# A change to a kernel

A Trainium2 kernel in raw Bass. Each change is traced through the code before it is run; then its result is given, and at the end why.

## The inputs

From the reference program:

~~~python
D_MODEL = 1024
BATCH = 1
SEQ = 256
DEPTH = 2
GRID_W = 64
CTX_LEN = 256
MIX_WIDTH = D_MODEL
A_WIDTH = MIX_WIDTH // 2
B_WIDTH = MIX_WIDTH - A_WIDTH
SHORT_CONV_W = 3
CONFORMER_CONV_W = 31
AB_IN = 3 * A_WIDTH + 2 * B_WIDTH
C_HEAD_DIM = 64
C_V_DIM = 2 * C_HEAD_DIM
C_HEADS = (MIX_WIDTH // 2) // C_V_DIM
C_QK = C_HEADS * 2 * C_HEAD_DIM
C_V = C_HEADS * C_V_DIM
HY_WIDTH = MIX_WIDTH - C_V
CD_IN = 2 * C_QK + C_V + 3 * HY_WIDTH
Q_BLOCK = 128
ROPE_THETA = 10000.0
HY_BANDS = 16
HY_EMB = 2 * HY_BANDS + 1
HY_ORDER = 64
HY_MIN_DECAY = math.log(1e-2) / 1.5
HY_MAX_DECAY = math.log(1e-2) / 0.3
N_EXPERTS = 16
EXPERT_FF = 1024
EC_CAPACITY = 2
NORM_EPS = 1e-6
SUBLN_EPS = 1e-5
NA_HEADS = 8
NA_HEAD_DIM = 64
NA_WIN_ROWS = 8
NA_WIN_COLS = 16
NA_QCOL_BLOCK = NA_WIN_COLS
NA_KCOL_BLOCK = 2 * NA_WIN_COLS
SW_HEADS = 8
SW_KV_HEADS = 2
SW_HEAD_DIM = 64
SW_WINDOW = 128
SW_BLOCK = 128
REL_BUCKETS = 32
REL_MAX_DIST = 128
D_FF = 2816
N_BRANCHES = 2
EPS = 1e-6
NEG = -1e30
def setup_inputs(seed=0):
    out = dict(first_inputs(seed))
    for name, value in second_inputs(seed + 1).items():
        if name != "x":
            out[name + "_2"] = value
    return out
def setup_inputs(seed=0):
    import zlib
    import numpy as np
    out = dict(_drawn_inputs(seed))
    spreads = {}
    factors = {'conv_b_bias': 7.278,
     'ln_b_g': 2.731,
     'ln_b_b': 8.0,
     'g_q': 4.969,
     'g_k': 5.701,
     'lam_q2': 8.0,
     'lam_k2': 6.277,
     'g_subln': 3.351,
     'hf_b1': 3.569,
     'hf_freq': 4.902,
     'hf_b2': 2.731,
     'mix_norm_2': 3.719,
     'b_gate_2': 8.0,
     'na_q_norm_2': 8.0,
     'na_k_norm_2': 8.0,
     'na_rpb_2': 4.141,
     'sw_q_norm_2': 8.0,
     'sw_k_norm_2': 8.0,
     'sw_sink_2': 8.0,
     't5_rel_table_2': 8.0}
    for name, (base, spread) in spreads.items():
        noise = np.random.default_rng([zlib.crc32(name.encode()), seed]).standard_normal(out[name].shape)
        drawn = base * np.exp(spread * noise) if base else spread * noise
        out[name] = jnp.asarray(drawn.astype(out[name].dtype))
    for name, factor in factors.items():
        out[name] = (out[name] * factor).astype(out[name].dtype)
    return out
~~~

## The kernel

This version passes the check below. Parts that the changes do not touch are left out, as marked.

~~~python
import math
import numpy as np
import concourse.bass as bass
from concourse import mybir
F32 = mybir.dt.float32
ACT = mybir.ActivationFunctionType
ALU = mybir.AluOpType
AX = mybir.AxisListType
P = 128
D = 1024
KB = D // P
T = 256
NS = 2
TT = T // P
AW = 512
JB = AW // P
HEADS = 4
NE, CAP = 16, 32
EG = 4
# ... lines 20 to 22 left out
GRID = 64
ROWS = T // GRID
NA_H, SW_H, DH = 8, 8, 64
# ... lines 26 to 29 left out
TWO_PI = 2.0 * math.pi
ROUND = 1.5 * 2.0 ** 23
SLOTS, SLOT = 14, 2048
# ... lines 33 to 35 left out
def columns(*names):
    at, out = 0, {}
    for name, n in names:
        out[name] = (at, n)
        at += n
# ... lines 41 to 54 stand in the diff
    return np.ascontiguousarray(v.reshape(-1, P).T)
def padded(v):
    out = np.zeros((P, v.shape[1]), np.float32)
    out[:v.shape[0]] = v
    return out
def twice(v):
    return np.concatenate([v, v]).reshape(P, 1)
def pack_vectors(a):
# ... lines 63 to 69 stand in the diff
    col["w_router"] = a["w_router"].reshape(2, KB, P, NE).transpose(2, 0, 1, 3).reshape(P, -1)
    return np.ascontiguousarray(np.concatenate([col[n] for n in VEC], axis=1))
def pack_layer_vectors(a):
    lots = []
    for l in range(LAYERS):
        col = {n: blocks(a[n + "_2"][l]) for n in ("ffn1_norm", "mix_norm", "ffn2_norm", "b_gate")}
        col |= {n: twice(a[n + "_2"][l]) for n in ("na_q_norm", "na_k_norm", "sw_q_norm", "sw_k_norm")}
        lots.append(np.concatenate([col[n] for n in LVEC], axis=1))
    return np.ascontiguousarray(np.concatenate(lots, axis=1))
def by_rows(m):
# ... lines 80 to 91 stand in the diff
    bands = np.linspace(1e-4, 15, 16, dtype=f32)
    ang = ((f32(TWO_PI / T) * t)[:, None] * bands[None]).astype(np.float64)
    z = np.concatenate([np.linspace(0.0, 1.0, T)[:, None], np.cos(ang), -np.sin(ang)], axis=1)
    dist = np.abs(t - T // 2) / (T // 2)
    rate = np.abs(np.linspace(math.log(1e-2) / 1.5, math.log(1e-2) / 0.3, AW))
    decay = np.exp(-dist[:, None].astype(np.float64) * rate[None])
# ... lines 98 to 115 stand in the diff
    na = np.where((k % GRID >= start) & (k % GRID < start + 16), 0.0, NEG)
    rel = np.arange(2 * T) - (T - 1)
# ... lines 118 to 129 left out
    def up(self, key=None, steps=1):
        self.n += steps * self.unit
        if key is not None:
            assert key not in self.table, key
            self.table[key] = self.n
        return self.sem, steps * self.unit
    def at(self, key):
        return self.sem, 1 if self.known is None else self.known[key]
    def now(self):
        return self.sem, self.n
# ... lines 140 to 142 left out
    def wait_ge(self, sem, value):
        if value > self.seen.get(sem.name, 0):
            self.seen[sem.name] = value
            self.eng.wait_ge(sem, value)
class Box:
    pass
def chunk_plan(a):
    plan = []
    def add(name, src):
        plan.append((name, src, src.shape[0] // P))
# ... lines 153 to 194 left out
    def ada_section(l, sec):
        for q in range(KB // 2):
            add(("ada_section", l, sec, q), a["w_ada"][l, 2 * P * q:2 * P * (q + 1), D * sec:D * sec + D])
# ... lines 198 to 204 stand in the diff
    experts(1)
    def ffn(l, n):
        gate, up, down = (a[f"ffn{n}_w_{x}_2"][l] for x in ("gate", "up", "down"))
# ... lines 208 to 224 left out
AB_STEPS = (("glu", 0), ("conv", 0), ("glu", 1), ("glu", 2), ("conv", 1), ("glu", 3), ("conv", 2), ("conv", 3))
# ... lines 226 to 234 left out
FIRST_BANK, TURN_BANK = 6, 7
# ... lines 236 to 238 left out
DOWN_PLACE = (2, 3, 0, 1, 2, 3, 0, 1, 0, 2, 3)
# ... lines 240 to 272 left out
        to = out[i:i + n].reshape(P, n, SLOT)
# ... lines 274 to 276 left out
def memory(nc):
    M = Box()
# ... lines 279 to 283 left out
        part = nc.alloc_sbuf_tensor_at(name, [P, n], F32, offset=at)[:, :]
# ... lines 285 to 289 left out
        at = top[0]
        top[0] = -(-(at + 4 * math.prod(shape)) // 32) * 32
        return put(name, at, *shape)
    class Carve:
        def __init__(self, at, end):
            self.at, self.end = at, end
        def __call__(self, name, *shape):
            at = -(-self.at // 8) * 8
            self.at = at + math.prod(shape)
            assert self.at <= self.end, (name, self.at, self.end)
            return put(name, arena + 4 * at, *shape)
    M.ring = [hold(f"ring{s}", 2 * SLOT) for s in range(SLOTS // 2)]
    M.H, M.U = hold("hidden", NS, KB, T), hold("normed", NS, KB, T)
    M.vec, M.kept = hold("vectors", NVEC), hold("kept", NKEPT)
    M.lvec = hold("layer_vectors", LAYERS, NLVEC)
    M.sinks = hold("sinks", LAYERS, SW_H)
    modulation = top[0]
    M.MOD = hold("modulation", 2, 6, KB, NS)
    M.FOLD = hold("folded_gains", 2, 2, KB, NS)
    M.small = hold("small", 256)
    M.cond = M.small.rearrange("p (k m) -> p k m", k=KB)
    M.eps = hold("epsilons", 2)
    arena = top[0]
    assert arena + 4 * ARENA <= nc.sbuf_usable_end
    M.banks = [nc.alloc_psum_tensor(f"bank{b}", [P, 512], F32) for b in range(8)]
# ... lines 315 to 321 stand in the diff
    c = Carve(0, end1)
    M.ada_row, M.ada_turned = c("ada_row", 512), c("ada_turned", 2, 32)
    after_ada = c.at
    ab.sq, ab.SG = c("ab_squares", 2, 512), c("ab_sigmoid", 512)
    low = c.at
    ab.rinv, ab.mean, ab.GI = c("ab_rinv", 512), c("ab_mean", 512), c("ab_gate_in", 512)
# ... lines 328 to 332 left out
    ab.z, ab.turns, ab.arg, ab.hid = c("hf_z", T), c("hf_turns", T), c("hf_arg", T), c("hf_hidden", T)
    ab.fw1, ab.fw2, ab.fw3 = c("hf_w1", 64), c("hf_w2", 64), c("hf_w3", AW)
    ab.sum = c("ab_ln_sum", 512)
    ab.first_sq = ab.Y.rearrange("p (s i) n -> p s i n", s=NS)
    ab.ones = ab.mean[:, 0:P]
    ab.decay = ab.Y[:, JB:JB + TT, :]
    M.moe = []
    for l in range(2):
        m = Box()
        S = NS - l
        m.streams = tuple(range(S))
# ... lines 344 to 346 left out
        m.root, m.rinv = c(f"moe{l}_root", 8), c(f"moe{l}_rinv", 8)
# ... lines 348 to 355 left out
        at = -(-third.at // 8) * 8
# ... lines 357 to 363 left out
        m.AF, m.POS, m.tmp = last(f"moe{l}_affinity", TT, S * NE), last(f"moe{l}_slot", TT, S * NE), last(f"moe{l}_tmp", TT * S, NE)
# ... lines 365 to 370 left out
    chunk = lambda name, at: put(name, arena + 4 * at, SLOT)
    n = end1 - 4 * SLOT - (2 * KB * NE + 2 * NE + 16)
    M.more_ring = {0: [[chunk("ring_filter_freq", end1 + TT * 2 * T), chunk("ring_pads", -(-low // 8) * 8)],
                       [chunk("ring_z", -(-low // 8) * 8 + SLOT), chunk("ring_filter", -(-high // 8) * 8)]],
                   1: [[put("ring_low", arena + 4 * n, 2 * SLOT)], [put("ring_high", arena + 4 * (n + 2 * SLOT), 2 * SLOT)],
                       [put("ring_far", arena + 4 * end1, 2 * SLOT)],
# ... lines 377 to 383 stand in the diff
    cd.PROD, cd.GO, cd.UT = c("cd_product", JB, T), c("cd_gate_out", JB, T), c("cd_product_t", TT, AW)
# ... lines 385 to 391 stand in the diff
            M.U[:, 1].rearrange("p k t -> p (k t)").rearrange("p (b n) -> p b n", b=4)]
    m = M.moe[1]
    M.squares = {"moe0": ab.sq, "moe1": m.SG.rearrange("p (n t) -> p n t", n=2), "cd": cd.sq}
    cd.last_sq = [M.moe[0].SG, cd.sq[:, 1], cd.sq[:, 0]]
    M.squares_sum = {"moe0": ab.SG, "moe1": m.HT.rearrange("p a b -> p (a b)")[:, 0:T], "cd": cd.rinv}
# ... lines 397 to 405 left out
    y.rinv = put("late_rinv", modulation, T)
# ... lines 407 to 415 left out
    heads = y.HID.rearrange("p n t -> p (n t)")
# ... lines 417 to 423 left out
    y.by_token = [spare[:, 1024 * i:1024 * i + 1024].rearrange("p (t f) -> p t f", t=TT) for i in range(2)]
# ... lines 425 to 430 left out
    y.g8, y.stats = [M.small[:, 2 * l:2 * l + 2] for l in range(LAYERS)], M.small[:, 16:16 + 16 * 8]
    y.rinv_t, y.rinv_8 = M.small[:, 144:144 + TT], M.small[:, 146:146 + TT]
    y.head_sums, y.head_roots = ([M.small[:, at + 16 * i:at + 16 * i + 16] for i in range(2)] for at in (160, 192))
# ... lines 434 to 441 left out
CD_FIRST = KB - 3
SHIFT_BANK = (3, 1)
SUM_BANK = (5, 2)
# ... lines 445 to 451 stand in the diff
        return M.vec[:, at:at + n]
    return vec
def kept_of(M, name):
    at, n = KEPT[name]
    return M.kept[:, at:at + n]
def layer_vec_of(M, l):
    def lvec(name, i=0):
        at = LVEC[name][0] + i
# ... lines 460 to 470 left out
def flat(x):
    return x.rearrange("p n t -> p (n t)")
# ... lines 473 to 475 left out
    S = Box()
    S.tensor = Signal(nc, "tensor_done", known)
    S.scalar = Signal(nc, "scalar_done", known)
    S.vector = Signal(nc, "vector_done", known)
    S.pool = Signal(nc, "pool_done", known)
    S.chunk = Signal(nc, "chunk_free", known)
    S.landed = [Signal(nc, f"landed{s}", known, 16) for s in range(SLOTS + 12)]
    S.into = {n: Signal(nc, f"in_{n}", known, 16) for n in
              ("vectors", "kept", "x", "ctx", "filter", "decay", "dft", "middle", "idft", "layers", "late", "sw_bias", "na_bias")}
    S.distance = Signal(nc, "out_distance", known, 16)
    S.sent = Signal(nc, "out_sent", known, 16)
# ... lines 487 to 489 left out
        self.plan, self.S = plan, S
# ... lines 491 to 495 left out
        at = lambda *name: self.index[name] // 2
        come = self.come = [at("expert", 0, 0, 0, 0) + 1, at("expert", 1, 0, 0, 0) + 3]
        go = [at("expert", 0, NE // 2, 0, 0), at("gate", 0, 1, 0)]
        waiting, self.place, self.before = list(range(own)), {}, {}
        last = {}
# ... lines 501 to 512 left out
        at = i % 2
# ... lines 514 to 517 left out
        before = self.before[i // 2]
# ... lines 519 to 522 left out
    def tile(self, name):
        i = self.index[name]
        return self.slots(i, 1)[0][0].rearrange("p (k n) -> p k n", k=self.plan[i][2])
    def arrival(self, i):
        return self.S.landed[2 * self.place[i // 2] + i % 2]
    def landed(self, name):
        i = self.first[self.index[name]]
        return self.arrival(i).at(i)
    def free(self, name, n=1):
        assert self.S.chunk.n + n == self.index[name] + 1, (name, self.S.chunk.n, self.index[name])
        return self.S.chunk.up(name, n)
# ... lines 534 to 536 left out
def sync_program(nc, a, out, M, S, ring):
# ... lines 538 to 549 left out
    for i, n in transfers(ring.plan):
# ... lines 551 to 557 left out
        for piece, (to, chunks) in enumerate(ring.slots(i, n)):
            last = piece == len(ring.slots(i, n)) - 1
# ... lines 560 to 563 left out
    for p in range(KB // 2):
# ... lines 565 to 567 left out
        nc.sync.dma_start(rows, M.late.h0[:, 4 * half:4 * half + 4, P * t:P * t + P]).then_inc(*S.sent.up("out" if p == KB // 2 - 1 else None))
# ... lines 569 to 571 left out
def tensor_program(nc, M, S, ring):
# ... lines 573 to 579 stand in the diff
    def turn(o, x):
        return nc.tensor.transpose(o, x, ident[0:x.shape[0], 0:x.shape[0]])
    def ada_columns(c):
# ... lines 583 to 586 left out
        for h in range(2):
            pe.wait_ge(*ring.landed(("ada_columns", h, c)))
# ... lines 589 to 601 left out
        tiles = [ring.tile(("ada", l, pair, h, q)) for h in range(2)]
# ... lines 603 to 626 left out
    def section_turn(sec):
        _, (b, at), row, _ = section_of(M, sec)
        pe.wait_ge(*A.at(("section_row", sec)))
        for c in range(2):
            ins = turn(bank[b][:, at + P * c:at + P * c + P], row[:, P * c:P * c + P])
        ins.then_inc(*done.up(("section_turn", sec)))
# ... lines 633 to 737 left out
        def product(b, tile, half, ks=range(KB)):
# ... lines 739 to 920 left out
        last = NE // EG - 1
# ... lines 922 to 979 left out
    def mixer_cd():
        cd = M.cd
# ... lines 982 to 986 left out
        square_sums_of(cd.last_sq[2], NS, 0, True).then_inc(*done.up(("cd", "sum")))
        section_part(4, 2)
# ... lines 989 to 1051 stand in the diff
            i = CONVS.index((c, n))
            tile = ring.tile(name)
            pe.wait_ge(*ring.landed(name))
            pe.wait_ge(*(V.at(("v", 0, i)) if i < 2 else A.at(("conv",) + CONVS[i - 2])))
            for half in range(2):
                for k in range(KB):
# ... lines 1058 to 1066 stand in the diff
            pe.wait_ge(*V.at(("probs", h, qt)))
# ... lines 1068 to 1079 stand in the diff
                ins = mm(bank[5][:, 0:T], cd.V[:, kb, P * h:P * h + P], cd.PT[:, kb, :], kb == 0, kb == 3)
            ins.then_inc(*done.up(("values", h)))
        def sub_sum(h):
            pe.wait_ge(*A.at(("sub_square", h)))
            mm(bank[5][:, T:2 * T], ones, cd.Y[:, h, :], True, True).then_inc(*done.up(("sub_sum", h)))
        def product_turned():
            pe.wait_ge(*V.at(("product", 1, 1)))
            pe.wait_ge(*A.at(("exp", HEADS - 1, 3)))
# ... lines 1088 to 1096 left out
        def back_in_time(blk):
            pe.wait_ge(*V.at("filtered"))
            pe.wait_ge(*I["idft"].at("all"))
            if blk in (0, 3):
                pe.wait_ge(*A.at(("conv",) + CONVS[4 if blk == 0 else 5]))
# ... lines 1102 to 1117 stand in the diff
        short_conv(0, 1)
# ... lines 1119 to 1163 left out
        def group(tag, c, squares, between=None, after_x=None, after_z=None, after_w=None):
# ... lines 1165 to 1241 left out
        def ffn(n, squares, between=None):
# ... lines 1243 to 1318 left out
        def heads_turned(r):
            def turn_heads(c):
                what = MIX_GROUPS[c][0]
                pe.wait_ge(*V.at(("head_normed", l, what, r)))
                if r:
                    pe.wait_ge(*A.at(("head", l, what, 0)))
                else:
                    pe.wait_ge(*A.at(("head", l, MIX_GROUPS[c - 1][0], 1) if c else ("mix", l, "root")))
                for j in range(2):
                    for t in range(TT):
                        f = T * r + P * j
                        ins = turn(bank[TURN_BANK][:, T * j + P * t:T * j + P * t + P], y.by_token[c % 2][:, t, f:f + P])
                ins.then_inc(*done.up(("head_turned", l, what, r)))
            return turn_heads
# ... lines 1333 to 1450 left out
def scalar_program(nc, a, M, S, ring):
    act = Engine(nc.scalar)
    done, V, TE, I = S.scalar, S.vector, S.tensor, S.into
    vec, bank = vec_of(M), M.banks
    H, U = M.H, M.U
    MAIN, SUB = M.eps[:, 0:1], M.eps[:, 1:2]
    def load(name, dst, src, key=None):
        nc.scalar.dma_start(dst, src).then_inc(*I[name].up(key))
# ... lines 1459 to 1466 stand in the diff
    def ada_row(l, pair):
        act.wait_ge(*S.chunk.at(("ada", l, pair, 1, KB // 2 - 1)))
        nc.scalar.copy(M.ada_row, bank[ADA_BANKS[l, pair][0]][:, :]).then_inc(*done.up(("ada_row", l, pair)))
    def ada_turned(l, pair):
        act.wait_ge(*TE.at(("ada_turn", l, pair)))
        if 3 * l + pair >= 2:
            act.wait_ge(*V.at(("ada",) + divmod(3 * l + pair - 2, 3)))
        nc.scalar.copy(turned_of(M, l, pair), bank[ADA_BANKS[l, pair][1]][:, :].rearrange("p (c j m) -> p c j m", c=4, j=4)[:, :, :, 0:NS]).then_inc(*done.up(("ada_turned", l, pair)))
    def section_row(sec):
        act.wait_ge(*S.chunk.at(("ada_section", 1, sec, KB // 2 - 1)))
        b, _, row, _ = section_of(M, sec)
        nc.scalar.copy(row, bank[b][:, 0:2 * P]).then_inc(*done.up(("section_row", sec)))
    def section_turned(sec):
        act.wait_ge(*TE.at(("section_turn", sec)))
        _, (b, at), _, turned = section_of(M, sec)
        nc.scalar.copy(turned.rearrange("p (c j s) -> p c j s", c=2, j=4),
                       bank[b][:, at:at + 2 * P].rearrange("p (c j m) -> p c j m", c=2, j=4)[:, :, :, 0:NS]).then_inc(*done.up(("section_turned", sec)))
# ... lines 1484 to 1492 left out
    def mixer_ab():
# ... lines 1494 to 1511 left out
        for c in range(KB // 2):
# ... lines 1513 to 1515 left out
            nc.scalar.copy(turned[:, c], bank[7][:, P * c:P * c + P].rearrange("p (j m) -> p j m", j=4)[:, :, 0:NS]).then_inc(*done.up(("ada_column_turned", c)))
            act.wait_ge(*V.at(("fold_columns", c)))
            for k in (2 * c, 2 * c + 1):
                act.wait_ge(*V.at(("ab", "scaled", k, 1)))
                nc.scalar.activation(U[:, 1, k, :], U[:, 1, k, :], ACT.Identity, bias=M.MOD[:, 0, 0, k, 1:2],
                                     scale=M.FOLD[:, 0, 0, k, 1:2]).then_inc(*done.up(("ab", "normed", k)))
        e = EARLY["decay"][0], EARLY["dft"][0]
        load("filter", ab.fw1[0:33, :], a["hf_w1"][0])
        load("filter", ab.fw2[0:64, :], a["hf_w2"][0])
        load("filter", ab.fw3[0:64, :], a["hf_w3"][0])
# ... lines 1526 to 1533 stand in the diff
        for n, (kind, j) in enumerate(AB_STEPS):
# ... lines 1535 to 1563 left out
        to = M.squares[tag][:, k % 2] if k else M.squares_sum[tag]
# ... lines 1565 to 1567 left out
        before = k - 3 if own else k - 2
# ... lines 1569 to 1643 left out
    def mixer_cd():
        cd = M.cd
# ... lines 1646 to 1648 left out
        act.wait_ge(*TE.at(("cd", "sum")))
# ... lines 1650 to 1677 stand in the diff
            i = CONVS.index((c, n))
            act.wait_ge(*S.chunk.at(("in_cd", conv_chunk(c, n))))
            act.wait_ge(*V.at(("conv",) + CONVS[i - 1] if i else "pad_zero"))
            nc.scalar.copy(cd.pad[:, :, 1:T + 1], bank[6 + i % 2][:, :].rearrange("p (c t) -> p c t", c=2)).then_inc(*done.up(("conv", c, n)))
        def scores(h):
            for b in range(4):
                act.wait_ge(*V.at(("score_max", h, b)))
                nc.scalar.activation(cd.E[h % 2][:, b, :], bank[b][:, :], ACT.Exp, bias=cd.stats[:, h % 2, b, 0:1],
                                     accum_out=cd.stats[:, h % 2, b, 1:2]).then_inc(*done.up(("exp", h, b)))
# ... lines 1687 to 1693 stand in the diff
            nc.scalar.activation(cd.Y[:, h, :], bank[5][:, 0:T], ACT.Square).then_inc(*done.up(("sub_square", h)))
# ... lines 1695 to 1697 left out
        def product_turned():
            for t in range(TT):
                act.wait_ge(*TE.at(("product_t", t)))
                nc.scalar.copy(cd.UT[:, t, :], bank[t][:, :]).then_inc(*done.up(("product_t", t)))
# ... lines 1702 to 1778 left out
        gain = {"qa": y.g8[l][:, 0:1], "ka": layer_vec_of(M, l)("na_k_norm"), "qs": y.g8[l][:, 1:2], "ks": layer_vec_of(M, l)("sw_k_norm")}
        def head_squares(sums, to, x, first):
            for h in range(x.shape[1] // DH):
                part = slice(DH * h, DH * h + DH)
                ins = nc.scalar.activation(to[:, part], x[:, part], ACT.Square, accum_out=sums[:, first + h:first + h + 1])
                ins.then_inc(*done.up())
# ... lines 1785 to 1896 left out
def vector_program(nc, M, S, ring):
    dve = Engine(nc.vector)
    done, A, TE, I = S.vector, S.scalar, S.tensor, S.into
    v = nc.vector
# ... lines 1901 to 1908 stand in the diff
        dve.wait_ge(*A.at(key))
        v.reciprocal(x, x).then_inc(*done.up(name))
        dve.wait_ge(*done.now())
    def ada(l, pair):
# ... lines 1913 to 1919 left out
    def section(sec):
# ... lines 1921 to 1923 left out
        to = M.MOD[:, 1, sec].rearrange("p (j c) s -> p j c s", c=2)
        v.tensor_tensor(to, turned, bias, ALU.add).then_inc(*done.up(("ada", 1, 2) if sec == 4 else ("ada_late",)))
# ... lines 1926 to 1933 left out
        x, turns, hi = ab.arg[0:64, :], ab.turns[0:64, :], 6.28125
# ... lines 1935 to 2088 left out
        rinv = m.rinv[:, 0:TT * S_]
# ... lines 2090 to 2095 left out
        by_token = m.tmp.rearrange("p (t s) e -> p t (s e)", t=TT)
# ... lines 2097 to 2108 left out
        src, dst, spare = bank[5][:, 0:T], m.W1, m.W0
# ... lines 2110 to 2207 left out
    def mixer_cd():
        cd = M.cd
        for n in (1, 2):
            dve.wait_ge(*A.at(("cd", "square", CD_FIRST + n)))
# ... lines 2212 to 2218 stand in the diff
        v.reciprocal(cd.tinv, cd.root).then_inc(*done.up())
        dve.wait_ge(*done.now())
        inverse = cd.tinv.rearrange("p (t s o) -> p s t o", s=NS, o=1).broadcast_to([P, NS, TT, P])
        ident = kept_of(M, "ident").rearrange("p (s t c) -> p s t c", s=1, t=1).broadcast_to([P, NS, TT, P])
        v.tensor_tensor(cd.diag.rearrange("p (s t) c -> p s t c", s=NS), ident, inverse, ALU.mult).then_inc(*done.up(("cd", "diagonal")))
        dve.wait_ge(*TE.at(("cd", "rinv")))
        scaled("cd", 1, 0, (0, 1), bank[5][:, :])
        dve.wait_ge(*TE.at("lambda_sums"))
        v.tensor_copy(cd.lam[:, 2:4], bank[7][:, 0:2]).then_inc(*done.up("lambda_copied"))
        section(4)
# ... lines 2229 to 2248 stand in the diff
            for half in range(2):
                blk = first // P + 2 * c + half
                o = cd.gated[:, T * half:T * half + T] if dst is None else dst[:, 2 * c + half, :]
                v.tensor_scalar(o, cd.pad[:, half, 0:T], vec("conv_d", blk), None, ALU.mult).then_inc(*done.up())
# ... lines 2253 to 2259 left out
                    v.tensor_tensor(cd.PROD[:, 2 * c + half, :], cd.PROD[:, 2 * c + half, :], o, ALU.mult).then_inc(*done.up(("product", c, half)))
# ... lines 2261 to 2295 left out
        def back_in_time(blk):
            y = cd.Y[:, HEADS + blk, :]
            dve.wait_ge(*TE.at(("hyena", blk)))
            v.scalar_tensor_tensor(out=y, in0=cd.PROD[:, blk, :], scalar=vec("hf_bias", blk), in1=bank[TIME_BANK[blk]][:, 0:T], op0=ALU.mult,
# ... lines 2300 to 2330 stand in the diff
        sub_norm(0)
        probs(2)
# ... lines 2333 to 2347 left out
    def gained(l, name, ks):
# ... lines 2349 to 2351 left out
        at = LVEC[name + "_norm"][0]
        gain = M.lvec[:, l, at + ks[0]:at + ks[-1] + 1].rearrange("p (k o) -> p k o", o=1).broadcast_to([P, len(ks), T])
        v.tensor_tensor(U[:, 0, ks[0]:ks[-1] + 1, :], M.late.h0[:, ks[0]:ks[-1] + 1, :], gain, ALU.mult).then_inc(*done.up((name, l, "gained", ks[-1])))
    def quarter_gained(l, name, half, t):
        at = LVEC[name + "_norm"][0] + 4 * half
        gain = M.lvec[:, l, at:at + 4].rearrange("p (k o) -> p k o", o=1).broadcast_to([P, 4, P])
        part = lambda x: x[:, 4 * half:4 * half + 4, P * t:P * t + P]
# ... lines 2359 to 2386 left out
        def weights_summed(tag, c, which=range(4)):
# ... lines 2388 to 2501 left out
            def add(to, x, what, key=None):
                w = product_of(what)
                dve.wait_ge(*done.now())
                v.tensor_tensor(to, x, w, ALU.add).then_inc(*done.up(key))
# ... lines 2506 to 2651 left out
def pool_program(nc, a, M, S, ring):
    pool = Engine(nc.gpsimd)
    done, V, A, TE, I = S.pool, S.vector, S.scalar, S.tensor, S.into
    y = M.late
    def squares_added(tag, n=KB - 1):
        to = M.squares_sum[tag]
# ... lines 2658 to 2665 left out
        gate, up, tw = ring.tile(names[0]), ring.tile(names[1]), y.TW[0]
# ... lines 2667 to 2692 left out
    for l in range(LAYERS):
# ... lines 2694 to 2698 left out
        for t in range(TT):
            for h in range(0, NA_H, 2):
                mask = y.NA_MASK[:, t, :].rearrange("p (o k) -> p o k", o=1).broadcast_to([P, 2, T])
                part = y.NA_BIAS[:, h:h + 2, t, :]
# ... lines 2703 to 2706 left out
    M, S = memory(nc), signals(nc, known)
    ring = Ring(plan, M, S)
# ... lines 2709 to 2716 left out
def lay_out(inputs):
    given = {n: np.asarray(v) for n, v in inputs.items()}
# ... lines 2719 to 2721 left out
    out["x_t"] = np.ascontiguousarray(by_rows(given["x"][0].T))
# ... lines 2723 to 2729 stand in the diff
    from concourse import bacc
# ... lines 2731 to 2742 left out
~~~

## The check

Each version is built for the chip and then run in the instruction-level simulator with its race detector on. The run must end, and the outputs must be finite and agree with the reference within bounds. A version can fail by a data race, a semaphore race, a deadlock, NaN or inf, wrong values, a read of memory that it has not written, or a refusal by the build. The simulator fills memory that was never written with NaN and refuses most reads of bytes that still belong to an earlier tile.

## Change 1, to the kernel above

~~~diff
--- before.py
+++ after.py
@@ -41,14 +41,16 @@
     return out, at
 VEC, NVEC = columns(("c", KB), ("c_ctx", KB), ("b_ada", 2 * 6 * KB), ("g_mix", 2 * KB), ("g_ffn", 2 * KB),
                     ("conv_a", TAPS_A * JB), ("conv_b", TAPS_B * JB), ("conv_b_bias", JB), ("ln_b_g", JB),
-                    ("ln_b_b", JB), ("g_q", 1), ("g_k", 1), ("lam_q1", 1), ("lam_q2", 1), ("lam_k1", 1),
+                    ("ln_b_b", JB), ("g_k", 1), ("lam_q1", 1), ("lam_q2", 1), ("lam_k1", 1),
                     ("lam_k2", 1), ("g_subln", 1), ("conv_d", 3 * 3 * JB), ("hf_bias", JB), ("hf_b1", 1),
                     ("hf_freq", 1), ("hf_b2", 1), ("w_router", 2 * KB * NE))
 LVEC, NLVEC = columns(("ffn1_norm", KB), ("mix_norm", KB), ("ffn2_norm", KB), ("b_gate", 2 * KB),
                       ("na_q_norm", 1), ("na_k_norm", 1), ("sw_q_norm", 1), ("sw_k_norm", 1))
-KEPT, NKEPT = columns(("ident", P), ("ones", P), ("halves", P), ("rope_swap", P), ("slot_no", CAP))
+KEPT, NKEPT = columns(("ident", P), ("ones", P), ("slot_no", CAP))
 EARLY, NEARLY = columns(("z", T), ("decay", TT * AW), ("dft", TT * 2 * T))
-MIDDLE, NMIDDLE = columns(("cos", T), ("sin", T), ("idft", 4 * T))
+MIDDLE, NMIDDLE = columns(("rope", 2 * TT * DH), ("gains", 4 * DH), ("idft", 4 * T))
+PAIRED = [32 * q + 16 * a + f for a in range(2) for q in range(2) for f in range(16)]
+PARTNER = PAIRED[32:] + PAIRED[:32]
 LATE, NLATE = columns(("na_mask", TT * T), ("bucket", 2 * T), ("table", SW_H))
 RELS = 33
 def blocks(v):
@@ -63,7 +65,7 @@
     col = {"c": blocks(a["c"]), "c_ctx": blocks(a["c_ctx"]), "b_ada": blocks(a["b_ada"]),
            "g_mix": blocks(a["g_mix"]), "g_ffn": blocks(a["g_ffn"]), "conv_a": blocks(a["conv_a"]),
            "conv_b": blocks(a["conv_b"]), "conv_b_bias": blocks(a["conv_b_bias"]), "ln_b_g": blocks(a["ln_b_g"]),
-           "ln_b_b": blocks(a["ln_b_b"]), "g_q": twice(a["g_q"][0]), "g_k": twice(a["g_k"][0]),
+           "ln_b_b": blocks(a["ln_b_b"]), "g_k": twice(a["g_k"][0][PAIRED]),
            "g_subln": blocks(a["g_subln"]), "conv_d": blocks(a["conv_d"]), "hf_bias": blocks(a["hf_bias"])}
     for n in ("lam_q1", "lam_q2", "lam_k1", "lam_k2", "hf_b1", "hf_freq", "hf_b2"):
         col[n] = padded(a[n][0].reshape(-1, 1))
@@ -80,12 +82,8 @@
     n = m.shape[0] // P
     return m.reshape(n, P, -1).transpose(1, 0, 2).reshape(P, -1)
 def kept_constants():
-    halves = np.kron(np.eye(2), np.ones((DH, DH)))
-    swap = np.zeros((P, P))
-    for f in range(P):
-        swap[f ^ 16, f] = 1.0
     slot_no = np.tile(np.arange(1, CAP + 1), (P, 1))
-    return np.concatenate([np.eye(P), np.ones((P, P)), halves, swap, slot_no], axis=1).astype(np.float32)
+    return np.concatenate([np.eye(P), np.ones((P, P)), slot_no], axis=1).astype(np.float32)
 def early_constants():
     f32 = np.float32
     t = np.arange(T, dtype=f32)
@@ -98,18 +96,19 @@
     ph = np.pi * np.outer(np.arange(T), np.arange(T) + 0.5) / T
     dft = np.concatenate([np.cos(ph), -np.sin(ph)], axis=1)
     return np.concatenate([padded(z.T), by_rows(decay), by_rows(dft)], axis=1).astype(f32)
-def middle_constants():
+def middle_constants(g_q, g_k):
     f32 = np.float32
     inv = (f32(10000.0) ** (-np.arange(16, dtype=f32) / f32(16))).astype(f32)
     tok = np.arange(T)
     row, col = (tok // GRID).astype(f32), (tok % GRID).astype(f32)
-    f = np.arange(P) % DH
-    ang = np.where((f < 32)[:, None], row[None], col[None]).astype(f32) * inv[f % 16][:, None]
+    f = np.array(PAIRED)
+    ang = np.where((f < 32)[None], row[:, None], col[:, None]).astype(f32) * inv[f % 16][None]
     ang = ang.astype(f32).astype(np.float64)
-    cos, sin = np.cos(ang), np.sin(ang) * np.where((f % 32 < 16), -1.0, 1.0)[:, None]
+    cos, sin = np.cos(ang), np.sin(ang) * np.where((f % 32 < 16), -1.0, 1.0)[None]
+    gains = np.tile(np.concatenate([g_q[PAIRED], g_q[PARTNER], g_k[PAIRED], g_k[PARTNER]]), (P, 1))
     ph = np.pi * np.outer(np.arange(T) + 0.5, np.arange(T) + T // 2) / T
     idft = np.concatenate([np.cos(ph), -np.sin(ph)], axis=0) / T
-    return np.concatenate([cos, sin, by_rows(idft)], axis=1).astype(f32)
+    return np.concatenate([by_rows(cos), by_rows(sin), gains, by_rows(idft)], axis=1).astype(f32)
 def late_constants(table):
     q, k = np.arange(T)[:, None], np.arange(T)[None]
     start = np.clip(q % GRID - 8, 0, GRID - 16)
@@ -198,7 +197,8 @@
     experts(0)
     ada_section(1, 4)
     for c0 in (512, 768, 0, 256, 1024, 1280, *(conv_chunk(*x) for x in CONVS)):
-        add(("in_cd", c0), a["w_in_cd"][0][:, c0:c0 + 256])
+        w = a["w_in_cd"][0][:, c0:c0 + 256]
+        add(("in_cd", c0), w.reshape(D, -1, DH)[:, :, PAIRED].reshape(D, -1) if c0 < 1024 else w)
     for c in range(KB // 2):
         add(("out_cd", c), a["w_out_cd"][0][:, 256 * c:256 * c + 256])
     ada_section(1, 5)
@@ -315,7 +315,7 @@
     end1 = ARENA - NMIDDLE - 2048 - TT * 2 * T
     far = Carve(end1, ARENA)
     M.dft, M.HF = far("dft", TT, 2 * T), far("filter_freq", 4, AW)
-    M.COS, M.SIN = far("cos", T), far("sin", T)
+    M.rope, M.gains = far("rope", 2, TT * DH), far("rope_gains", 4, DH)
     at = far.at
     M.idft, M.htok = far("idft", 4, T), Carve(at, ARENA)("hf_taps", TT, AW)
     ab = M.ab = Box()
@@ -377,7 +377,10 @@
                        [M.H[:, 1].rearrange("p k t -> p (k t)"), M.U[:, 1].rearrange("p k t -> p (k t)")]]}
     cd = M.cd = Box()
     c = Carve(0, end1)
-    cd.var_q, cd.var_k = c("cd_var_q", HEADS, T), c("cd_var_k", HEADS, NS * T)
+    cd.by_token, cd.rotated = c("cd_by_token", 4, 512), c("cd_rotated", 512)
+    cd.turns = {"q": c("cd_rotation_q", 2, TT * DH), "k": M.rope}
+    cd.head_sums, cd.head_roots = c("cd_head_sums", 6, 8), c("cd_head_roots", 6, 8)
+    c = Carve(KB * T + 2 * TT * TT * P, end1)
     again = Carve(0, c.at)
     cd.Y, cd.PT = again("cd_y", KB, T), again("cd_probs_t", 2 * TT, TT * P)
     cd.Q, cd.K, cd.V = c("cd_q", HEADS, T), c("cd_k", HEADS, NS * T), c("cd_v", NS * TT, HEADS * P)
@@ -385,7 +388,7 @@
     cd.sq, cd.rinv = c("cd_squares", 2, 512), c("cd_rinv", 512)
     cd.pad, cd.gated = c("cd_pad", 2, T + 2), cd.UT[:, 0, :]
     cd.t1, cd.t2 = cd.sq[:, 0, :], cd.sq[:, 1, :]
-    cd.stats, cd.lam, cd.gq8, cd.gsub = c("cd_stats", 2, 4, 4), c("cd_lam", 4), c("cd_gq", 1), c("cd_gsub", 1)
+    cd.stats, cd.lam, cd.gsub = c("cd_stats", 2, 4, 4), c("cd_lam", 4), c("cd_gsub", 1)
     cd.root, cd.tinv = c("cd_root", NS * TT), c("cd_token_rinv", NS * TT)
     cd.diag = cd.rinv.rearrange("p (c t) -> p c t", c=NS * TT)
     cd.E = [M.H[:, 1].rearrange("p k t -> p (k t)").rearrange("p (b n) -> p b n", b=4),
@@ -445,7 +448,8 @@
 ADA_BANKS = {(l, pair): (6, 7) for l, pair in ((0, 1), (0, 2), (1, 0))} | {(1, 1): (3, 4)}
 SPECTRUM_BANK = {0: 2, 2: 3, 1: 0, 3: 1}
 TIME_BANK = (6, 0, 1, 7)
-SWAP_BANK = {"k": (6, 7, 6, 7), "q": (6, 7, 4, 5)}
+HEAD_TILES = (("k", 0, 0), ("k", 0, 1), ("k", 1, 0), ("k", 1, 1), ("q", 0, 0), ("q", 0, 1))
+CD_VALUES_BANK = {(1, 0): 0, (1, 1): 1, (0, 0): 6, (0, 1): 7}
 def vec_of(M):
     def vec(name, i=0, n=1):
         at = VEC[name][0] + i
@@ -573,7 +577,7 @@
     pe = Engine(nc.tensor)
     done, V, A, I = S.tensor, S.vector, S.scalar, S.into
     vec, bank = vec_of(M), M.banks
-    ident, ones, halves, swap = (kept_of(M, n) for n in ("ident", "ones", "halves", "rope_swap"))
+    ident, ones = (kept_of(M, n) for n in ("ident", "ones"))
     U = M.U
     def mm(o, lhsT, rhs, start, stop):
         return nc.tensor.matmul(o, lhsT, rhs, start=start, stop=stop, skip_group_check=True)
@@ -989,63 +993,49 @@
         section_part(4, 3)
         pe.wait_ge(*V.at(("cd", "diagonal")))
         mm(bank[5][:, :], ones, flat(cd.diag), True, True).then_inc(*done.up(("cd", "rinv")))
-        def project_head(what, h, c0, x, n):
-            name = ("in_cd", c0 + 256 * (h // 2))
-            tile = ring.tile(name)
-            pe.wait_ge(*ring.landed(name))
-            for k in range(KB):
-                pe.wait_ge(*A.at(("cd", "normed", k, NS - 1)))
-                ins = mm(bank[h][:, 0:n], tile[:, k, P * (h % 2):P * (h % 2) + P], x(k), k == 0, k == KB - 1)
-            ins.then_inc(*(ring.free(name) if h % 2 else done.up((what, "product", h))))
-        def norm_head(what, h, n):
-            b = 4 + h % 2
-            if what == "q" or h >= 2:
-                pe.wait_ge(*A.at((what, "root", h - 2) if h >= 2 else ("k", "root", h + 2)))
-            pe.wait_ge(*A.at((what, "square", h)))
-            mm(bank[b][:, 0:n], halves, cd.sq[:, h % 2, 0:n], True, True).then_inc(*done.up((what, "sum", h)))
-        def rope_k(h):
-            pe.wait_ge(*V.at(("k", "normed", h)))
-            if h:
-                pe.wait_ge(*V.at("lambda_copied" if h == 1 else ("k", "sines", h - 2)))
-            mm(bank[SWAP_BANK["k"][h]][:, 0:T], swap, cd.K[:, h, 0:T], True, True).then_inc(*done.up(("k", "swapped", h)))
-        def rope_q(h):
-            pe.wait_ge(*V.at(("q", "normed", h)))
-            pe.wait_ge(*(A.at(("q", "root", h)) if h >= 2 else V.at(("k", "sines", h + 2))))
-            mm(bank[SWAP_BANK["q"][h]][:, 0:T], swap, cd.Q[:, h, :], True, True).then_inc(*done.up(("q", "swapped", h)))
-        for h in range(HEADS):
-            if h == 3:
-                pe.wait_ge(*A.at(("section_turned", 4)))
-            project_head("k", h, 512, lambda k: U[:, :, k, :], 512)
-            if h == 0:
-                section_turn(4)
-                pe.wait_ge(*V.at("lambda_products"))
-                mm(bank[7][:, 0:2], ones, cd.lam[:, 0:2], True, True).then_inc(*done.up("lambda_sums"))
-            if h >= 1:
-                norm_head("k", h - 1, 512)
-            if h >= 2:
-                rope_k(h - 2)
-        for h in range(HEADS):
-            pe.wait_ge(*A.at(("k", "square", h)))
-            project_head("q", h, 0, lambda k: U[:, 0, k, :], T)
-            if h == 0:
-                norm_head("k", 3, 512)
-            else:
-                norm_head("q", h - 1, T)
-                if h < 3:
-                    rope_k(h + 1)
-                else:
-                    rope_q(0)
-        def values_in(s, t, between=None):
-            b = 6 + t
-            pe.wait_ge(*V.at(("q", "sines", t) if s else ("v", 1, t)))
-            names = [("in_cd", 1024), ("in_cd", 1280)]
+        def by_token(b, names, s, t, between=None):
             for c, name in enumerate(names):
+                tile = ring.tile(name)
                 pe.wait_ge(*ring.landed(name))
                 for k in range(KB):
-                    ins = mm(bank[b][:, 256 * c:256 * c + 256], U[:, s, k, P * t:P * t + P], ring.tile(name)[:, k, :],
-                             k == 0, k == KB - 1)
+                    pe.wait_ge(*A.at(("cd", "normed", k, s)))
+                    ins = mm(bank[b][:, 256 * c:256 * c + 256], U[:, s, k, P * t:P * t + P], tile[:, k, :], k == 0, k == KB - 1)
                 if c == 0 and between:
                     between()
+            return ins
+        def heads(i):
+            what, s, t = HEAD_TILES[i]
+            names = [("in_cd", c0) for c0 in ((512, 768) if what == "k" else (0, 256))]
+            last = i in (3, 5)
+            by_token(i, names, s, t).then_inc(*(ring.free(names[1], 2) if last else done.up(("heads", i))))
+        def heads_turned(i):
+            pe.wait_ge(*V.at(("heads", i)))
+            if i >= 2:
+                pe.wait_ge(*A.at(("heads_turned", i - 2)))
+            elif i == 1:
+                pe.wait_ge(*V.at("lambda_copied"))
+            for h in range(HEADS):
+                ins = turn(bank[6 + i % 2][:, P * h:P * h + P], cd.by_token[:, i % 4, P * h:P * h + P])
+            ins.then_inc(*done.up(("heads_turned", i)))
+        heads(0)
+        section_turn(4)
+        pe.wait_ge(*V.at("lambda_products"))
+        mm(bank[7][:, 0:2], ones, cd.lam[:, 0:2], True, True).then_inc(*done.up("lambda_sums"))
+        heads(1)
+        pe.wait_ge(*A.at(("section_row", 4)))
+        heads(2)
+        pe.wait_ge(*A.at(("section_turned", 4)))
+        heads(3)
+        heads(4)
+        heads_turned(0)
+        heads_turned(1)
+        heads(5)
+        heads_turned(2)
+        heads_turned(3)
+        def values_in(s, t, between=None):
+            pe.wait_ge(*(V.at(("heads", t)) if s else A.at(("heads_turned", 4 + t))))
+            names = [("in_cd", 1024), ("in_cd", 1280)]
+            ins = by_token(CD_VALUES_BANK[s, t], names, s, t, between)
             ins.then_inc(*(ring.free(names[1], 2) if (s, t) == (0, TT - 1) else done.up(("v", s, t))))
         def short_conv(c, n):
             name = ("in_cd", conv_chunk(c, n))
@@ -1058,9 +1048,9 @@
                     ins = mm(bank[6 + i % 2][:, T * half:T * half + T], tile[:, k, P * half:P * half + P], U[:, 0, k, :], k == 0, k == KB - 1)
             ins.then_inc(*ring.free(name))
         def scores(h):
-            pe.wait_ge(*V.at(("q", "roped", h)))
+            pe.wait_ge(*A.at(("heads_turned", 5)))
             for b in range(4):
-                pe.wait_ge(*(A.at(("exp", h - 1, b)) if h else A.at(("q", "square", b))))
+                pe.wait_ge(*(A.at(("exp", h - 1, b)) if h else V.at(("v", 1, b) if b < 2 else ("heads", b))))
                 p0 = 64 * (b % 2)
                 mm(bank[b][:, :], cd.Q[p0:p0 + 64, h, P * (b // 2):P * (b // 2) + P], cd.K[p0:p0 + 64, h, :], True, True).then_inc(*done.up(("scores", h, b)))
         def turned(h, qt):
@@ -1068,12 +1058,12 @@
             if qt or h:
                 pe.wait_ge(*A.at(("turned", h, 0) if qt else ("turned", h - 1, 1)))
             else:
-                pe.wait_ge(*V.at(("q", "sines", 2)))
+                pe.wait_ge(*V.at(("heads", 4)))
             for kb in range(4):
                 ins = turn(bank[4][:, P * kb:P * kb + P], cd.E[h % 2][:, 2 * qt, P * kb:P * kb + P])
             ins.then_inc(*done.up(("turned", h, qt)))
         def values(h):
-            pe.wait_ge(*V.at(("attended", h - 1) if h else ("q", "sines", 3)))
+            pe.wait_ge(*V.at(("attended", h - 1) if h else ("heads", 5)))
             pe.wait_ge(*V.at(("v", 0, TT - 1)))
             pe.wait_ge(*A.at(("turned", h, 1)))
             for kb in range(4):
@@ -1102,16 +1092,15 @@
             for f in range(4):
                 ins = mm(bank[TIME_BANK[blk]][:, 0:T], M.HF[:, f, P * blk:P * blk + P], M.idft[:, f, :], f == 0, f == 3)
             ins.then_inc(*done.up(("hyena", blk)))
-        values_in(1, 0, lambda: norm_head("q", 3, T))
-        rope_q(1)
+        values_in(1, 0)
+        heads_turned(4)
+        values_in(1, 1, lambda: heads_turned(5))
         scores(0)
-        rope_q(2)
-        values_in(1, 1, lambda: rope_q(3))
+        values_in(0, 0)
         turned(0, 0)
-        values_in(0, 0)
+        values_in(0, 1)
         scores(1)
         turned(0, 1)
-        values_in(0, 1)
         short_conv(0, 0)
         values(0)
         turned(1, 0)
@@ -1459,8 +1448,8 @@
     def root(key, o, total, scale, eps):
         nc.scalar.activation(o, total, ACT.Sqrt, bias=eps, scale=scale).then_inc(*done.up(key))
     def shifted(tag, l, n, streams):
-        for k in range(KB):
-            for s in streams:
+        for s in streams:
+            for k in range(KB):
                 act.wait_ge(*V.at((tag, "scaled", k, s)))
                 nc.scalar.activation(U[:, s, k, :], U[:, s, k, :], ACT.Identity,
                                      bias=M.MOD[:, l, 3 * n, k, s:s + 1]).then_inc(*done.up((tag, "normed", k, s)))
@@ -1526,8 +1515,8 @@
         load("filter", ab.z, a["early"][:, 0:e[0]], "all")
         load("decay", flat(ab.decay), a["early"][:, e[0]:e[1]], "all")
         load("dft", flat(M.dft), a["early"][:, e[1]:], "all")
-        load("middle", M.COS, a["middle"][:, 0:T])
-        load("middle", M.SIN, a["middle"][:, T:2 * T], "all")
+        load("middle", flat(M.rope), a["middle"][:, 0:T])
+        load("middle", flat(M.gains), a["middle"][:, T:2 * T], "all")
         load("layers", M.lvec.rearrange("p l n -> p (l n)"), a["layer_vectors"])
         load("layers", M.sinks.rearrange("p l n -> p (l n)"),
              bass.AP(tensor=a["sw_sink_2"].tensor, offset=0, ap=[[0, P], [1, LAYERS * SW_H]]), "all")
@@ -1650,28 +1639,35 @@
         root(("cd", "root"), cd.root, bank[0][:, 0:NS * TT], 1.0 / D, MAIN)
         shifted("cd", 1, 0, (0, 1))
         section_row(4)
-        def copy_head(what, h, dst, n):
-            act.wait_ge(*(S.chunk.at(("in_cd", (512 if what == "k" else 0) + 256 * (h // 2))) if h % 2 else TE.at((what, "product", h))))
-            nc.scalar.copy(dst[:, h, :], bank[h][:, 0:n]).then_inc(*done.up((what, "copied", h)))
-        def norm_head(what, h, n, var):
-            if h >= 2 or what == "q":
-                act.wait_ge(*TE.at((what, "sum", h - 2) if h >= 2 else ("k", "sum", 2 + h)))
-            nc.scalar.activation(cd.sq[:, h % 2, 0:n], bank[h][:, 0:n], ACT.Square).then_inc(*done.up((what, "square", h)))
-            act.wait_ge(*TE.at((what, "sum", h)))
-            root((what, "root", h), var[:, h, :], bank[4 + h % 2][:, 0:n], 1.0 / DH, MAIN)
-        for h in range(HEADS):
-            if h:
-                norm_head("k", h - 1, 512, cd.var_k)
-            copy_head("k", h, cd.K, 512)
-            if h == 0:
-                section_turned(4)
-        norm_head("k", 3, 512, cd.var_k)
-        act.wait_ge(*V.at(("ada", 1, 2)))
-        for h in range(HEADS):
-            if h:
-                norm_head("q", h - 1, T, cd.var_q)
-            copy_head("q", h, cd.Q, T)
-        norm_head("q", 3, T, cd.var_q)
+        section_turned(4)
+        def head_squares(i):
+            act.wait_ge(*(S.chunk.at(("in_cd", 768 if i == 3 else 256)) if i in (3, 5) else TE.at(("heads", i))))
+            if i >= 4:
+                act.wait_ge(*TE.at(("heads_turned", i - 4)))
+            for h in range(2 * HEADS):
+                part = slice(DH * h, DH * h + DH)
+                nc.scalar.activation(cd.by_token[:, i % 4, part], bank[i][:, part], ACT.Square,
+                                     accum_out=cd.head_sums[:, i, h:h + 1]).then_inc(*done.up())
+            act.wait_ge(*done.now())
+            root(("head_root", i), cd.head_roots[:, i, :], cd.head_sums[:, i, :], 1.0 / DH, MAIN)
+        def heads_out(i):
+            what, s, t = HEAD_TILES[i]
+            act.wait_ge(*TE.at(("heads_turned", i)))
+            to = cd.Q[:, :, P * t:P * t + P] if what == "q" else cd.K[:, :, T * s + P * t:T * s + P * t + P]
+            got = bank[6 + i % 2][:, :].rearrange("p (h t) -> p h t", h=HEADS)
+            key = done.up(("heads_turned", i))
+            if s:
+                nc.scalar.activation(to, got, ACT.Identity, scale=vec("g_k")).then_inc(*key)
+            else:
+                nc.scalar.copy(to, got).then_inc(*key)
+        for i in range(4):
+            head_squares(i)
+        heads_out(0)
+        head_squares(4)
+        heads_out(1)
+        head_squares(5)
+        for i in range(2, 6):
+            heads_out(i)
         act.wait_ge(*V.at("lambda_copied"))
         nc.scalar.activation(cd.lam[:, 2:4], cd.lam[:, 2:4], ACT.Exp).then_inc(*done.up("lambda"))
         def short_conv(c, n):
@@ -1687,7 +1683,7 @@
         def turned(h, qt):
             act.wait_ge(*TE.at(("turned", h, qt)))
             if h == 0:
-                act.wait_ge(*V.at(("q", "roped", HEADS - 1)))
+                act.wait_ge(*V.at(("heads", 5)))
             nc.scalar.copy(cd.PT[:, :, P * qt:P * qt + P], bank[4][:, :].rearrange("p (k q) -> p k q", k=4)).then_inc(*done.up(("turned", h, qt)))
         def values(h):
             act.wait_ge(*TE.at(("values", h)))
@@ -1901,8 +1897,8 @@
     vec, bank = vec_of(M), M.banks
     H, U = M.H, M.U
     def scaled(tag, l, n, streams, rinv):
-        for k in range(KB):
-            for i, s in enumerate(streams):
+        for i, s in enumerate(streams):
+            for k in range(KB):
                 v.scalar_tensor_tensor(out=U[:, s, k, :], in0=H[:, s, k, :], scalar=M.FOLD[:, l, n, k, s:s + 1],
                                        in1=rinv[:, i * T:i * T + T], op0=ALU.mult, op1=ALU.mult).then_inc(*done.up((tag, "scaled", k, s)))
     def invert(key, x, name=None):
@@ -2212,7 +2208,13 @@
             dve.wait_ge(*done.now())
             v.tensor_tensor(cd.last_sq[n], cd.last_sq[n - 1], cd.last_sq[n], ALU.add).then_inc(*done.up(("cd", "squares") if n == 2 else None))
         v.tensor_tensor(cd.lam[:, 0:2], vec("lam_q1", 0, 2), vec("lam_k1", 0, 2), ALU.mult).then_inc(*done.up("lambda_products"))
-        v.tensor_scalar(cd.gq8, vec("g_q"), DH ** -0.5, None, ALU.mult).then_inc(*done.up())
+        dve.wait_ge(*I["middle"].at("all"))
+        for what, at, scale in (("q", 0, DH ** -0.5), ("k", 2, 1.0)):
+            for n in range(2):
+                gain = M.gains[:, at + n, :].rearrange("p (o f) -> p o f", o=1).broadcast_to([P, TT, DH])
+                to, x = (z[:, n, :].rearrange("p (t f) -> p t f", t=TT) for z in (cd.turns[what], M.rope))
+                v.scalar_tensor_tensor(out=to, in0=x, scalar=scale, in1=gain, op0=ALU.mult, op1=ALU.mult).then_inc(*done.up())
+            dve.wait_ge(*done.now())
         v.tensor_scalar(cd.gsub, vec("g_subln"), 1.0 - LAM_INIT, None, ALU.mult).then_inc(*done.up("gains"))
         v.memset(cd.pad, 0.0).then_inc(*done.up("pad_zero"))
         dve.wait_ge(*A.at(("cd", "root")))
@@ -2229,20 +2231,29 @@
         fold(1, 1)
         dve.wait_ge(*done.now())
         router_weights(1)
-        dve.wait_ge(*I["middle"].at("all"))
-        def norm_head(what, x, h, n, var, gain):
-            invert((what, "root", h), var[:, h, :])
-            v.scalar_tensor_tensor(out=x[:, h, :], in0=x[:, h, :], scalar=gain, in1=var[:, h, :], op0=ALU.mult, op1=ALU.mult).then_inc(*done.up((what, "normed", h)))
-        def rope_head(what, x, h):
-            tmp = cd.rinv[:, T * (h % 2):T * (h % 2) + T]
-            dve.wait_ge(*TE.at((what, "swapped", h)))
-            v.tensor_tensor(tmp, bank[SWAP_BANK[what][h]][:, 0:T], M.SIN, ALU.mult).then_inc(*done.up((what, "sines", h)))
-            v.tensor_tensor(x[:, h, 0:T], x[:, h, 0:T], M.COS, ALU.mult).then_inc(*done.up())
+        def heads(i):
+            what, s, t = HEAD_TILES[i]
+            x, rotated = cd.by_token[:, i % 4, :], (cd.rotated, cd.rinv)[i % 2]
+            invert(("head_root", i), cd.head_roots[:, i, :])
+            by_head = lambda z: z.rearrange("p (h f) -> p h f", f=DH)
+            inv = cd.head_roots[:, i, :].rearrange("p (h o) -> p h o", o=1).broadcast_to([P, 2 * HEADS, DH])
+            ins = v.tensor_tensor(by_head(x), by_head(bank[i][:, :]), inv, ALU.mult)
+            if s:
+                ins.then_inc(*done.up(("heads", i)))
+                return
+            ins.then_inc(*done.up())
+            halves = lambda z: z.rearrange("p (h a f) -> p h a f", a=2, f=DH // 2)
+            cos, sin = (cd.turns[what][:, n, DH * t:DH * t + DH].rearrange("p (o a f) -> p o a f", o=1, a=2).broadcast_to(
+                [P, 2 * HEADS, 2, DH // 2]) for n in range(2))
             dve.wait_ge(*done.now())
-            v.tensor_tensor(x[:, h, 0:T], x[:, h, 0:T], tmp, ALU.add).then_inc(*done.up((what, "roped", h)))
+            v.tensor_tensor(halves(rotated), halves(x)[:, :, ::-1, :], sin, ALU.mult).then_inc(*done.up())
+            dve.wait_ge(*done.now())
+            v.tensor_tensor(halves(x), halves(x), cos, ALU.mult).then_inc(*done.up())
+            dve.wait_ge(*done.now())
+            v.tensor_tensor(x, x, rotated, ALU.add).then_inc(*done.up(("heads", i)))
         def values_in(s, t):
             dve.wait_ge(*(S.chunk.at(("in_cd", 1280)) if (s, t) == (0, TT - 1) else TE.at(("v", s, t))))
-            v.tensor_copy(cd.V[:, 2 * s + t, :], bank[6 + t][:, :]).then_inc(*done.up(("v", s, t)))
+            v.tensor_copy(cd.V[:, 2 * s + t, :], bank[CD_VALUES_BANK[s, t]][:, :]).then_inc(*done.up(("v", s, t)))
         def short_conv(c, n):
             first, dst = ((512, cd.PROD), (1024, None), (0, cd.GO))[n]
             dve.wait_ge(*A.at(("conv", c, n)))
@@ -2300,31 +2311,19 @@
                                    op1=ALU.add).then_inc(*done.up(("hyena", blk)))
             dve.wait_ge(*done.now())
             v.tensor_tensor(y, y, cd.GO[:, blk, :], ALU.mult).then_inc(*done.up(("hyena_gated", blk)))
-        gk = vec("g_k")
-        norm_head("k", cd.K, 0, 512, cd.var_k, gk)
-        for h in range(1, HEADS):
-            norm_head("k", cd.K, h, 512, cd.var_k, gk)
-            rope_head("k", cd.K, h - 1)
-        norm_head("q", cd.Q, 0, T, cd.var_q, cd.gq8)
-        rope_head("k", cd.K, 3)
-        norm_head("q", cd.Q, 1, T, cd.var_q, cd.gq8)
-        rope_head("q", cd.Q, 0)
-        norm_head("q", cd.Q, 2, T, cd.var_q, cd.gq8)
-        norm_head("q", cd.Q, 3, T, cd.var_q, cd.gq8)
-        rope_head("q", cd.Q, 1)
+        for i in range(len(HEAD_TILES)):
+            heads(i)
         values_in(1, 0)
+        values_in(1, 1)
         scores(0)
-        rope_head("q", cd.Q, 2)
-        rope_head("q", cd.Q, 3)
         dve.wait_ge(*A.at("lambda"))
         v.scalar_tensor_tensor(out=cd.lam[:, 0:1], in0=cd.lam[:, 2:3], scalar=LAM_INIT, in1=cd.lam[:, 3:4], op0=ALU.add,
                                op1=ALU.subtract).then_inc(*done.up("lambda"))
         probs(0)
-        values_in(1, 1)
         values_in(0, 0)
+        values_in(0, 1)
         scores(1)
         probs(1)
-        values_in(0, 1)
         short_conv(0, 0)
         short_conv(0, 1)
         scores(2)
@@ -2723,7 +2722,7 @@
     out["ctx_t"] = np.ascontiguousarray(by_rows(given["ctx"][0].T))
     out["vectors"] = pack_vectors(given)
     out["layer_vectors"] = pack_layer_vectors(given)
-    out["kept"], out["early"], out["middle"], out["late"] = (kept_constants(), early_constants(), middle_constants(),
+    out["kept"], out["early"], out["middle"], out["late"] = (kept_constants(), early_constants(), middle_constants(given["g_q"][0], given["g_k"][0]),
                                                             late_constants(given["t5_rel_table_2"]))
     return out, plan
 def kernel(**inputs):
~~~

### Trace

1. The hunks, in order:
- Columns: `g_q` leaves `VEC`; `halves` and `rope_swap` leave `KEPT`; `MIDDLE` becomes rope, gains, idft; `PAIRED` and `PARTNER` are new.
- Packing: `g_k` is permuted; `kept_constants` loses two matrices; `middle_constants` makes token-major cos and sin, plus gains.
- `chunk_plan`: w_in_cd columns below 1024 are permuted within each 64.
- Memory: `M.rope` and `M.gains` replace `COS` and `SIN`. `by_token`, `rotated`, `turns`, `head_sums` and `head_roots` replace `var_q` and `var_k`. `gq8` goes.
- Tables: `HEAD_TILES` and `CD_VALUES_BANK` replace `SWAP_BANK`.
- Tensor: token-major `heads(i)` in bank i, transposes in banks 6 and 7, values in banks 0, 1, 6, 7; new waits in `scores`, `turned`, `values`; new issue order.
- Scalar: `shifted` loops streams outermost; `middle` loads are renamed; `section_turned(4)` moves; `head_squares` and `heads_out` are new; the wait on `("ada", 1, 2)` goes.
- Vector: `scaled` loops streams outermost; gain products, `heads(i)` and values banks are new.
- `lay_out` passes both gains.

2. Widths of the middle input. rope is 2·2·64 = 256, gains 4·64 = 256, idft 1024: 1536, the former 256+256+1024. `M.rope` takes columns 0:256 and `M.gains` 256:512. `at = far.at` stays put, so idft and the taps do not move.

3. Is the rotation still the same function? `PAIRED` is 0..15, 32..47, then 16..31, 48..63. Entry j and entry j+32 differ by 16, the old swap `f ^ 16`. Sin is negative where `f % 32 < 16`, the first half. The output is x·g[PAIRED]·cos + swapped x·g[PARTNER]·sin. Scaling by the inverse RMS commutes with the swap, and the 1/8 is in both q products. K and Q share the permutation, so dot products are kept. Context K has no rotation and takes `scale=vec("g_k")`, laid out by `twice(...[PAIRED])` to match transposed partitions. The values agree.

4. Does the in-place product for k destroy q's source? Q reads `M.rope` first, then `dve.wait_ge(*done.now())` stands before k writes it. The DMA is covered by `I["middle"].at("all")`.

5. Memory: `by_token` 2048 + `rotated` 512 + turns 256 + 48 + 48 = 2912. The new carve starts at KB*T + 2*TT*TT*P = 2048 + 1024 = 3072, where the old variances ended. Q, K, V stay in place. `cd.Y` covers 0:2048 and `cd.PT` 2048:3072. PT's first write waits for `V.at(("heads", 5))`, after the last use of `rotated` and `turns`. Y's first write follows TE values(0), which the tensor queue issues after transpose 5, so its readers of `by_token` are through.

6. Reuse of `by_token`, four slots. Tiles 0 to 3 take slots 0 to 3. Tile 4 takes slot 0 and its squares wait for `TE.at(("heads_turned", 0))`; that transpose waited for V heads 0. Tile 5 waits likewise for 1. For each tile, Vector's write waits for `head_root`, issued after a wait on all eight squares. The square outputs are thus overwritten only when finished, and the PSUM bank passes from Scalar to Vector in order.

7. Do the Vector steps read stale data? The reciprocal is followed by `done.now()`, then normalize, wait, swapped product, wait, cosine product, wait, add. `rotated` alternates with `cd.rinv`; the diagonal in `cd.rinv` was consumed before TE's `("cd", "rinv")`. Operands have three free dimensions, 8 × 2 × 32, as many as the existing diagonal product. The reversed half is a step of -32; the printed lines do not show the builder's slicing, so its acceptance is not guessed at.

8. Banks. Heads write 0 to 5. Bank 0 was read by Scalar's root, which precedes every normed value. Bank 5 holds the inverse RMS read by `scaled`; tile 2 needs all `("cd","normed",k,1)`, so both halves were read before tile 5. The waits for `section_row` and `section_turned` stand before tiles 2 and 3. Bank 7 holds lambda sums and transpose 1 waits for `lambda_copied`. Transposes 2 to 5 wait for the output two earlier. Values (1,0) and (1,1) wait for V heads 0 and 1; values (0,t) wait for A `heads_turned` 4+t. Scores wait per bank on v(1,0), v(1,1), heads 2, heads 3. Banks 4 and 5 wait for heads 4 and 5. Each of these waits covers the previous reader.

9. The interleaved `heads_turned(5)` sits inside values (1,1), after the first column group of bank 1. It writes bank 7. The second group's start clears bits in bank 1, but the first group is complete by then, so no accumulation is lost.

10. Ring: tile 3 frees two chunks with the key of 768, tile 5 two with 256, values two with 1280. The assertion holds: 512, 768 become n, n+1, and count n plus 2 equals index n+1 plus 1. Scalar waits use exactly 768 and 256. The keys for 512 and 0 are no longer entered, and their printed users are removed.

11. Is there a cycle? Tensor: tiles 0–4, turns 0, 1, tile 5, turns 2, 3. Scalar: squares 0–3, out 0, squares 4, out 1, squares 5, out 2–5. Turn 1 needs root 1 only; squares 5 need tile 5 and turn 1; turn 3 needs out 1. Later, turn (0,0) waits for probs(0), before v(0,0) on Vector. v(0,1) then follows on Tensor, before Vector's scores(1). All progress.

12. Stream-outer loops: a wait for (k, last stream) still implies (k, 0), since all of stream 0 now comes first. Head tile 0 waits for stream 0 of each k explicitly.

13. The removed `act.wait_ge(*V.at(("ada", 1, 2)))`: what did it guard? It stood before Q and `var_q` writes. Q's new write waits for transpose 4, which waits for V heads 4, later than `section(4)` on Vector. If `turned` of section 4 lay in 0:2048, Scalar's new early squares would meet Vector's read. `section_of` is left out, so its location is not settled; the early gain product at 2560 carries the same uncertainty.

14. Weighing: arithmetic, banks, ring counts and queue order close on printed lines. The riskiest new access is tile 4's reuse of `by_token` slot 0, closed by `act.wait_ge(*TE.at(("heads_turned", i - 4)))`. What remains is the unseen place of section 4's turned row, where a data race would be the failure. The forecast is a pass.

Verdict before the run: it passes the check (chance of passing: 69 in 100).

### Result

The version failed with a data race.

~~~text
RaceCondition: Single-core race (core 0)
WRITE(cd_by_token_144) without proper synchronization with prior op READ(ada_turned_73) which is DVE instruction #556, but this WRITE is only synchronized with DVE instructions through #554.
Prior Instruction I-11679 : DVE TensorTensor wait:S[scalar_done]>=213 out=[dt.float32@modulation_62_set+160:[[192, 128], [1, 16]]] in=[dt.float32@ada_turned_73_set+32:[[64, 128], [2, 4], [8, 2], [1, 2]], dt.float32@vectors_58_set+96:[[597, 128], [1, 8], [0, 2]]] op=AluOpType.add  update:S[vector_done]++1
Current Instruction I-9461 : ACT Activation wait:S[tensor_done]>=129 out=[dt.float32@cd_by_token_144_set+512:[[2048, 128], [1, 64]], dt.float32@cd_head_sums_147_set+8:[[48, 128], [1, 1]]] in=[dt.float32@bank1_set:[[512, 128], [1, 64]], 0, 1, 0] func=ActivationFunctionType.Square  update:S[scalar_done]++1
~~~

## Trying a fix

Step 13 found this fault. The message settles its open case: `ada_turned_73` lies under `cd_by_token_144`, DVE #556 is `section(4)`'s addition, and I-9461 is the first square of `head_squares(1)`, ordered only through #554. The removed wait on `("ada", 1, 2)` must stand before the squares.

~~~diff
--- before.py
+++ after.py
@@ -1661,4 +1661,5 @@
             else:
                 nc.scalar.copy(to, got).then_inc(*key)
+        act.wait_ge(*V.at(("ada", 1, 2)))
         for i in range(4):
             head_squares(i)
~~~

The wait orders every square after the addition in `section(4)`. It adds no cycle: Vector needs the lambda sums and `section_turned(4)`, and Tensor issues the section turn and the sums before tile 1, while Scalar has copied the turned row already. No count or space changes. The remaining risk is a second race, hidden so far, where the later slots or the rotation buffers meet a left-out tenant. A pass is likely. Chance of passing: 86 in 100.

The patched version passed the check.

The run confirms that the wait ends the reported race, and the check found no second one; the patched version was not run on a chip. The patch cures the fault but adds more order than needed: "must stand before the squares" holds from tile 1 on, while tile 0's squares write floats 0 to 511 and lose their freedom to overlap Vector's addition. By the printed ranges a wait before `head_squares(1)` alone would keep it.

## Why change 1 failed

Rule, from the message: a write on one engine needs an order after another engine's last read of the same bytes. `TE.at(("heads", 1))` gives none after `section(4)`. Before the change the wait on `("ada", 1, 2)` stood ahead of `var_q`, the tenant of those bytes. A chip is exposed too: the overview page of the Trainium skill calls unsynchronised access to the same memory a real hazard; the section-4 modulation could come out wrong.

The trace in hindsight. Step 13 raised the right question about the removed wait, then left it: "its location is not settled". Step 5 added up the new carve but never laid it over the older one. The printed `M.ada_row, M.ada_turned = c("ada_row", 512), c("ada_turned", 2, 32)` gives `ada_turned` floats 512 to 575, inside by_token slot 1 at 512 to 1023. That `section_of` returns this buffer was likely from the name and from the removed wait, and the message confirms it.

In the passing kernel `var_q` took floats 0 to 1023 and `var_k` began at 1024. Step 13 guarded Q's new write but not the squares, the new tenant of `var_q`'s bytes. It also gave the gain product at 2560 the same uncertainty, though 2560 is clear of 512 to 575. Step 14 then ranked slot 0's reuse as the riskiest access; the first use of slot 1 was the one at fault.

To carry over. When a change removes a cross-engine wait or lays new buffers over an arena, compute the float ranges of the earlier tenants and name, for each first write that overlaps one, the order that puts it after that tenant's last use on another engine.
